# A change to a kernel

A Trainium2 kernel in Tile. Each change is traced through the code before it is run; then its result is given, and at the end why.

## The inputs

From the reference program:

~~~python
D_MODEL = 1024
BATCH = 1
SEQ = 256
DEPTH = 1
CONV_CH = D_MODEL // 2
CONV_WIDTH = 31
DA_HEADS = 4
DA_HEAD_DIM = 64
DA_V_DIM = 2 * DA_HEAD_DIM
ATTN_W = DA_HEADS * DA_V_DIM
N_BRANCH = 2
COL_CONV = 2 * CONV_CH
COL_Q = DA_HEADS * 2 * DA_HEAD_DIM
COL_K = DA_HEADS * 2 * DA_HEAD_DIM
COL_V = ATTN_W
COL_GATE = N_BRANCH * D_MODEL
IN_COLS = COL_CONV + COL_Q + COL_K + COL_V + COL_GATE
N_GROUPS = 4
EXPERTS_PER_GROUP = 8
N_EXPERTS = N_GROUPS * EXPERTS_PER_GROUP
TOP_K_IN_GROUP = 2
D_EXPERT = D_MODEL // 2
Q_BLOCK = 128
ROW_BLOCK = 128
EPS = 1e-6
HEAD_DIM = 64
GROUP_WIDTH = D_MODEL // 4
MIX_WIDTH = 4 * GROUP_WIDTH
N_GROUP_HEADS = GROUP_WIDTH // HEAD_DIM
SHORT_CONV_K = 3
DSWA_CONFIGS = ((128, 1), (512, 4), (2048, 16))
POOL_WINDOWS = (2, 4, 8, 16)
POOL_GROUP = GROUP_WIDTH // len(POOL_WINDOWS)
ROPE_THETA = 500000.0
ROPE_DIM = HEAD_DIM // 4
MEM_LEN = 256
XA_HEADS = 4
XA_HEAD_DIM = D_MODEL // XA_HEADS
D_FF = ((8 * D_MODEL // 3 + 127) // 128) * 128
def setup_inputs(seed=0):
    out = dict(first_inputs(seed))
    for name, value in second_inputs(seed + 1).items():
        if name != "x":
            out[name + "_2"] = value
    return out
def setup_inputs(seed=0):
    import zlib
    import numpy as np
    out = dict(_drawn_inputs(seed))
    spreads = {}
    factors = {'conv_ln_b': 2.8,
     'lambda_q1': 3.451,
     'b_router_group': 3.178,
     'b_router_expert': 3.179,
     'g_mix_2': 3.519,
     'b_forget_2': 64.0,
     'pool_scale_2': 8.0,
     'g_xa_2': 8.0,
     'g_mem_2': 8.0,
     'g_ffn_2': 18.015}
    for name, (base, spread) in spreads.items():
        noise = np.random.default_rng([zlib.crc32(name.encode()), seed]).standard_normal(out[name].shape)
        drawn = base * np.exp(spread * noise) if base else spread * noise
        out[name] = __import__('jax').numpy.asarray(drawn.astype(out[name].dtype))
    for name, factor in factors.items():
        out[name] = (out[name] * factor).astype(out[name].dtype)
    return out
~~~

## The kernel

This version passes the check below. Parts that the changes do not touch are left out, as marked.

~~~python
import math
from contextlib import ExitStack
import numpy as np
import concourse.bass as bass
import concourse.tile as tile
from concourse import mybir
from concourse.bass import ds
F32 = mybir.dt.float32
F32R = mybir.dt.float32r
I32 = mybir.dt.int32
AF = mybir.ActivationFunctionType
OP = mybir.AluOpType
AX = mybir.AxisListType
PSUM = bass.MemoryType.PSUM
P = 128
T = 256
D = 1024
KT = D // P
EPS = 1e-6
NEG = -1e30
N_EXP = 32
CAP = 32
CH = 4096
FF = 2816
NFF = FF // P
SLOTS = 23
K1 = 5
K2 = 6
RING = (8, 14, 19, 22, 7, 9, 14, 11)
KV_PLACE = {36: 2, 52: 2}
AHEAD = 3
LAG = 5
TAPS = 3
HEAD_STEP = 2
LAST = 14
NATURAL = 1
ATT = (2, 1)
LNY = (1, 1, 1, 1, 1, 1, 1)
SQ_ACT = 0
QN_ACT = 0
AHEAD_OF_LAST = (1, 4)
MEM_AT = 12
FILL = 1
MOE_KV = 8
MOE_AT = 6
RANK = 4
V_PLACE = 3
MIX_PART = 3
XA_PART = 4
FULL = [('w1', 8), ('w1', 9), ('w1', 11), ('w1', 13), ('w1', 15), ('w1', 17), ('w1', 19)]
NACT = 0
ACT_EVERY = 2
KV_EARLY = sum(KV_PLACE.values()) + MOE_KV
LAM_INIT = 0.8 - 0.6 * math.exp(-0.3 * 0)
class Cols:
    def __init__(self, spec):
        self.at = {}
        n = 0
        for name, w in spec:
            self.at[name] = (n, w)
            n += w
        self.n = n
PAR = Cols(
# ... lines 64 to 70 left out
CON = Cols(
# ... lines 72 to 77 left out
    def put(name, a):
        o, w = CON.at[name]
        c[:, o : o + w] = a
# ... lines 81 to 105 left out
def blocks_T(w, cols=P):
    k, n = w.shape
    b = w.reshape(k // P, P, n // cols, cols).transpose(1, 2, 0, 3)
    return b.reshape(P, -1)
def blocks_N(w):
    return w.reshape(KT, P, 512).transpose(1, 0, 2).reshape(P, -1)
def chunks(*parts):
    a = np.concatenate(parts, 1)
    n = a.shape[1] // 2048
    return np.ascontiguousarray(a.reshape(P, n, 2048).transpose(1, 0, 2))
def pack(x):
    f = {k: np.asarray(v) for k, v in x.items()}
    par = np.zeros((P, PAR.n), np.float32)
    def put(name, a):
        o, w = PAR.at[name]
        par[:, o : o + w] = a
    def chan(v):
        return v.reshape(-1, P).T
# ... lines 124 to 129 left out
    put("q_g", np.tile(f["q_norm_g"][0], 2)[:, None])
    put("k_g", np.tile(f["k_norm_g"][0], 2)[:, None])
# ... lines 132 to 143 left out
    o, _ = PAR.at["b_f"]
    par[:8, o] = np.tile(f["b_forget_2"][0], 2)
# ... lines 146 to 166 left out
    four = lambda a, k, n: a.reshape(8, 4, k, P, n, 512).transpose(0, 4, 2, 3, 1, 5).reshape(8, k * n, P, 2048)
    we = np.concatenate([four(eg, KT, 1), four(eu, KT, 1), four(ed, 4, 2)], 1)
    con, dil = pack_constants()
    arrays = {
# ... lines 171 to 184 left out
        "pos": np.ascontiguousarray(f["positions_2"][0].reshape(2, P).T),
        "we": we,
        "eye": np.ascontiguousarray(
            np.broadcast_to(np.eye(N_EXP, dtype=np.float32).reshape(N_EXP, 1, N_EXP), (N_EXP, P, N_EXP))
# ... lines 189 to 192 left out
    def __init__(self, at):
        self.at = at
    def __getitem__(self, index):
        return self.at(index[1])[:, index[2]]
class Net:
    def __init__(self, ctx, tc, io, out, probe=None):
        self.ctx, self.tc, self.nc, self.io, self.out = ctx, tc, tc.nc, io, out
        self.probe = probe or (lambda *a: None)
        self.uid = 0
        self.threads = []
        self.blocks = []
        self.splits = []
        self.staged = []
        self.before_rest = lambda: None
        self.filler = lambda: None
        self.horizon = 0
    def nm(self, base):
        self.uid += 1
        return f"{base}_{self.uid}"
    def t(self, pool, shape, tag, dt=F32, bufs=None):
        kw = {} if bufs is None else {"bufs": bufs}
        return pool.tile(shape, dt, tag=tag, name=self.nm(tag), **kw)
    def bank(self):
        return self.t(self.ps, [P, 512], "ps")
    def k1(self, dt=F32):
        return self.t(self.scratch, [P, T], "k1", dt, K1)
    def k2(self, dt=F32):
        return self.t(self.scratch, [P, 2 * T], "k2", dt, K2)
    def spawn(self, gen, delay=0):
        th = [gen, delay]
        self.threads.append(th)
        return th
    def after(self, delay, *fns):
        def run():
            for f in fns:
                f()
            return
            yield
        return self.spawn(run(), delay)
    def tick(self):
        for th in list(self.threads):
            if th[1] > 0:
                th[1] -= 1
                continue
            try:
                n = next(th[0])
                th[1] = (n or 1) - 1
            except StopIteration:
                self.threads.remove(th)
    def finish(self, *ths):
        while any(th in self.threads for th in ths):
            for th in ths:
                if th in self.threads:
                    try:
                        next(th[0])
                    except StopIteration:
                        self.threads.remove(th)
    def slot(self, dt=F32):
        i = self.free_slots.pop(0)
        return i, self.t(self.slots, [P, 2048], f"slot{i}", dt, 1)
    def again(self, slot, dt):
        i = slot[0]
        return i, self.t(self.slots, [P, 2048], f"slot{i}", dt, 1)
    def release(self, *slots):
        for s in slots:
            self.free_slots.append(s[0])
        self.pump()
    def load_next(self):
        key, src = self.coming.pop(0)
        s = self.slot()
        if key == ("w1", 0):
            for c in (slice(0, 1024), slice(1024, 2048)):
                self.nc.sync.dma_start(s[1][:, c], src[:, c])
        else:
            self.nc.sync.dma_start(s[1][:], src)
        self.loaded[key] = s
    def pump(self, limit=None):
        if limit is not None:
            self.limit = limit
        while self.coming and len(self.loaded) < self.limit and self.free_slots:
            self.load_next()
    def take(self, key):
        while key not in self.loaded:
            assert self.coming and self.free_slots, (key, len(self.loaded))
            self.load_next()
        return self.loaded[key][1]
    def done(self, key):
        self.release(self.loaded.pop(key))
    def queue(self, name, shapes):
        n = len(shapes)
        return [
            ((name, j // 2), j % 2, s, j % 2 == 1 or j == n - 1, (name == "wkv" and j < KV_EARLY) or (name, j) in FULL) for j, s in enumerate(shapes)
        ]
    def split_next(self):
        key, half, shape, last, full = self.blocks.pop(0)
        w = self.take(key)[:, half * 1024 : half * 1024 + 1024]
        r = lambda a: a.rearrange("p (k c) -> p k c", **dict(zip("kc", shape)))
        done = lambda: self.done(key) if last else None
        self.horizon -= 1
        if full:
            self.staged.append((None, (r(w),), done))
            return
        s = self.slot(F32R)
        hi, lo = s[1][:, :1024], s[1][:, 1024:]
        self.nc.scalar.activation(hi, w, AF.Copy)
        def low():
            self.nc.vector.tensor_tensor(lo, w, hi.bitcast(F32), OP.subtract)
            done()
        self.staged.append((low, (r(hi), r(lo)), lambda: self.release(s)))
    def complete(self):
        low, parts, release = self.staged.pop(0)
        if low:
            low()
        self.splits.append((parts, release))
    def next_block(self):
        self.fill_splits()
        if not self.splits:
            if not self.staged:
                self.split_next()
            self.complete()
        return self.splits.pop(0)
    def fill_splits(self):
        for _ in range(len(self.staged)):
            self.complete()
        while len(self.splits) + len(self.staged) < AHEAD + 1 and self.horizon > 0 and self.free_slots:
            self.split_next()
    def par(self, name, j=0, w=1):
        o, _ = PAR.at[name]
        return self.params[:, o + j : o + j + w]
    def con(self, name, j=0, w=None):
        o, n = CON.at[name]
        return self.consts[:, o + j : o + (n if w is None else j + w)]
# ... lines 325 to 331 left out
        for _ in range(3):
# ... lines 333 to 339 left out
    def stat(self, st, sq, first, last):
        for tt in range(2):
            self.nc.tensor.matmul(
                st[:, tt : tt + 1], sq[:, tt * P : tt * P + P], self.ones[:, :1],
                start=first and tt == 0, stop=last, skip_group_check=True,
            )
    def rstd(self, st, n, rn):
        v = self.t(self.sm, [P, 2], "var")
        self.nc.vector.tensor_scalar(v[:], st[:, :2], 1.0 / n, EPS, OP.mult, OP.add)
        y = self.rsqrt(v[:], 2)
        self.nc.vector.tensor_copy(rn[:], y[:])
        dg = self.k1()
        for tt in range(2):
            self.nc.vector.tensor_scalar(
                dg[:, tt * P : tt * P + P], self.ident[:], y[:, tt : tt + 1], None, OP.mult
            )
        return dg
    def spread(self, dg, rb):
        pb = self.bank()
        self.nc.tensor.matmul(pb[:, :T], self.ones[:], dg[:], start=True, stop=True)
        self.nc.scalar.activation(rb[:], pb[:, :T], AF.Copy)
    def hilo(self, hi, lo, src, scale=None):
        nc = self.nc
        if scale is None:
            nc.scalar.activation(hi, src, AF.Copy)
            nc.vector.tensor_tensor(lo, src, hi.bitcast(F32), OP.subtract)
        else:
            nc.scalar.activation(hi, src, AF.Copy, scale=scale)
            nc.vector.scalar_tensor_tensor(lo, src, scale, hi.bitcast(F32), OP.mult, OP.subtract)
    def mm3(self, out, l, r, start, stop, **kw):
        mm = self.nc.tensor.matmul
        mm(out, l[0], r[0], start=start, stop=False, **kw)
        mm(out, l[0], r[1], start=False, stop=False, **kw)
        mm(out, l[1], r[0], start=False, stop=stop, **kw)
    def projT(self, out, w, h, ks, col=0, start=None, stop=None):
        for k in ks:
            a = k == ks[0] if start is None else start and k == ks[0]
            z = k == ks[-1] if stop is None else stop and k == ks[-1]
            c = slice(col, col + P)
            if len(w) == 1:
                self.nc.tensor.matmul(out, w[0][:, k, c], h[2][:, k, :], start=a, stop=z)
            else:
                self.mm3(out, (w[0][:, k, c], w[1][:, k, c]), (h[0][:, k, :], h[1][:, k, :]), a, z)
    def nextT(self, out, h):
        w, release = self.next_block()
        self.projT(out, w, h, range(KT))
        release()
    def firstT(self, out, h):
        w, release = self.next_block()
        for n, (a, b) in enumerate(((0, 0), (0, 1), (1, 0))):
            for k in range(KT):
                self.nc.tensor.matmul(out, w[a][:, k, :], h[b][:, k, :], start=n + k == 0, stop=n == 2 and k == KT - 1)
        release()
    def partT(self, outs, h, first, rest):
        ws = []
        for o in outs:
            ws.append(self.next_block())
            self.projT(o, ws[-1][0], h, first, stop=False)
            yield None
        self.before_rest()
        for i, (o, (w, release)) in enumerate(zip(outs, ws)):
            self.projT(o, w, h, rest, start=False)
            release()
            yield i
# ... lines 404 to 418 left out
    def pair(self):
        s = [self.slot(F32R), self.slot(F32R)]
        return [a[1][:].rearrange("p (k t) -> p k t", t=T) for a in s], s
    def norm_begin(self, gname):
        n = type("Norm", (), {})()
        n.h, n.slots = self.pair()
        n.g = gname
        n.sum = self.t(self.sm, [P, T], "sq_sum", bufs=2)
        n.sq = {}
        n.rn = self.t(self.sm, [P, 2], "rn", bufs=3)
        n.rb = self.t(self.sm, [P, T], "rb", bufs=2)
        return n
    def norm_high(self, n, src, i):
        self.nc.scalar.activation(n.h[0][:, i, :], src, AF.Copy, scale=self.par(n.g, i))
        n.sq[i] = self.k1() if n.sq else n.sum
        self.nc.scalar.activation(n.sq[i][:], src, AF.Square)
    def norm_low(self, n, src, i):
        self.nc.vector.scalar_tensor_tensor(
            n.h[1][:, i, :], src, self.par(n.g, i), n.h[0][:, i, :].bitcast(F32), OP.mult, OP.subtract
        )
        if n.sq[i] is not n.sum:
            self.nc.vector.tensor_tensor(n.sum[:], n.sum[:], n.sq[i][:], OP.add)
    def norm_piece(self, n, src, i):
        self.norm_high(n, src, i)
        yield
        self.norm_low(n, src, i)
    def norm_end(self, n):
        st = self.bank()
        self.stat(st, n.sum, True, True)
        yield
        dg = self.rstd(st, D, n.rn)
        yield
        self.spread(dg, n.rb)
    def build(self):
        tc, nc, ctx = self.tc, self.nc, self.ctx
        pool = lambda n, b, **k: ctx.enter_context(tc.tile_pool(name=n, bufs=b, **k))
# ... lines 455 to 457 left out
        self.slots = pool("slots", 1)
        self.ps = pool("ps", 8, space=PSUM)
        self.free_slots = list(range(SLOTS))
        self.loaded = {}
        self.limit = 0
        self.xT = self.cp.tile([P, KT, T], F32, name="xT")
        self.params = self.cp.tile([P, PAR.n], F32, name="params")
        self.consts = self.cp.tile([P, CON.n], F32, name="consts")
        self.ident = self.cp.tile([P, P], F32, name="ident")
        self.ones = self.cp.tile([P, P], F32, name="ones")
# ... lines 468 to 480 left out
        at = 0
# ... lines 482 to 512 left out
    def block1(self):
        tc, nc = self.tc, self.nc
        mult = nc.vector.tensor_tensor
# ... lines 516 to 518 left out
        mm = nc.tensor.matmul
# ... lines 520 to 526 left out
        self.pos = cp.tile([P, 2], I32, name="pos")
# ... lines 528 to 535 left out
        for _ in range(2):
            self.split_next()
        for _ in range(2):
# ... lines 539 to 566 left out
        nlam = cp.tile([P, 1], F32, name="nlam")
        def prepare():
# ... lines 569 to 573 left out
            lam_s = cp.tile([P, 2], F32, name="lam_s")
# ... lines 575 to 586 left out
        def tap(i, j):
            a = acc[:, i, :]
            if j == 0:
                ts(a, y[:, i, 0:T], half_taps[:, i, 0:1], self.par("dw_b", i), OP.mult, OP.add)
            else:
                stt(a, y[:, i, j : j + T], half_taps[:, i, j : j + 1], a, OP.mult, OP.add)
# ... lines 593 to 595 left out
        def filler():
            if extra:
                extra.pop(0)()
            elif FILL:
                taps(1)
        self.filler = filler
        def taps(k):
            for _ in range(min(k, len(pending))):
                at = next((n for n, p in enumerate(pending) if p[0] != last[0]), 0)
                last[0] = pending[at][0]
                tap(*pending.pop(at))
                left[0] -= 1
        def convolve():
            while left[0] or added[0] < NACT:
                taps(TAPS)
                yield
# ... lines 612 to 641 left out
        waiting = []
# ... lines 643 to 656 left out
        def keys(i):
            for _ in range(4 * KV_PLACE.get(i, 0)):
                next(self.kv)
                self.tick()
# ... lines 661 to 663 left out
        ss = cp.tile([P, 2, 2, 8], F32, name="ss")
# ... lines 665 to 714 left out
        def keep_v():
            for tt in range(2):
                act(v[:, tt, :], pv[tt][:], AF.Copy)
        for b, _ in enumerate(self.projN(pv, h)):
# ... lines 719 to 724 left out
        s0 = cp.tile([P, 2, 4], F32, name="s0")
        def head(hd):
            mx, sums = self.t(self.sm, [P, 4], "mx"), self.t(self.sm, [P, 4], "sums")
            ps, pr = [], []
            for c in range(2):
                s = self.bank()
                rows = slice(64 * c, 64 * c + 64)
                mm(s[:, :P], qT[rows, hd, :P], kT[rows, hd, :P], start=True, stop=True)
                mm(s[:, P : P + T], qT[rows, hd, P:], kT[rows, hd, :], start=True, stop=True)
                ps.append(s)
            yield
            for c in range(2):
                m = self.k2()
                for tt, sl in halves:
# ... lines 739 to 741 left out
                    )
                pr.append(m)
            ts(mx[:], mx[:], -0.125, None, OP.mult)
            yield
# ... lines 746 to 757 left out
            yield
            pt = self.bank()
            for b in range(3):
                nc.tensor.transpose(pt[:, b * P : b * P + P], pr[0][:, b * P : b * P + P], ident)
            yield
            aT = self.k2()
            act(aT[:, :384], pt[:, :384], AF.Copy)
            yield
            if not po:
                po.extend([self.bank(), self.bank()])
            hs = slice(hd * P, hd * P + P)
            mm(po[0][:, hs], aT[:, 0:P], v[:, 0, hs], start=True, stop=True)
            mm(po[1][:, hs], aT[:, P : 2 * P], v[:, 0, hs], start=True, stop=False)
            mm(po[1][:, hs], aT[:, 2 * P : 3 * P], v[:, 1, hs], start=False, stop=True)
        os = cp.tile([P, 2, 4], F32, name="os")
        half_slot = lambda s: [s[1][:, 1024 * j : 1024 * j + 1024].rearrange("p (k t) -> p k t", t=T) for j in range(2)]
# ... lines 774 to 809 left out
        def layer_norm(c_hl):
# ... lines 811 to 816 left out
            def centre(i):
                mult(acc[:, i, :], acc[:, i, :], mu[:], OP.subtract)
# ... lines 819 to 839 left out
            for i in range(4):
                z, th = self.k1(), self.k1()
                act(z[:], acc[:, i, :], AF.Identity, scale=half_ln[:, i : i + 1], bias=half_ln[:, 4 + i : 5 + i])
                act(th[:], z[:], AF.Tanh)
                zs.append(z)
                ths.append(th)
            yield LNY[6]
            for i in range(4):
# ... lines 848 to 850 left out
        def gate_g(i, pg):
            act(gates(i), pg[:], AF.Tanh, scale=0.5)
        a_slot = c_slot = None
        def watch():
# ... lines 855 to 859 left out
            while a_slot is None or c_slot is None:
                if hd < 4 and wait == 0:
                    heads.append(self.spawn(head(hd)))
                    hd += 1
                    wait = HEAD_STEP
                wait = max(wait - 1, 0)
                if a_slot is None and hd == 4 and not any(t in self.threads for t in heads):
                    self.release(qk_slot)
                    a_slot = self.slot(F32R)
                    marks["att"] = self.spawn(attended(half_slot(a_slot)))
                if c_slot is None and conv not in self.threads:
                    self.release(y_slot)
                    c_slot = self.slot(F32R)
# ... lines 873 to 886 left out
        def finish(mark):
            while mark not in marks or marks[mark] in self.threads:
                self.tick()
        self.pump(RING[7])
        keys(36)
        finish("att")
# ... lines 893 to 899 left out
            def gate_a(q=q, pg=pg):
                for m in range(2):
                    g = gates(2 * q + m)
                    stt(g[:, T:], g[:, T:], 1.0, pg[:, m * T : m * T + T], OP.add, OP.mult)
# ... lines 904 to 910 left out
        def gate_c(q, pg):
            if q == 2:
                m_slots.append(self.again(g_slots[0], F32R))
            for m in range(2):
                g = gates(2 * q + m)
                stt(g[:, :T], g[:, :T], 1.0, pg[:, m * T : m * T + T], OP.add, OP.mult)
                mult(g[:, :T], g[:, :T], g[:, T:], OP.add)
            for m in range(2):
                i = 2 * q + m
                self.hilo(m_hl[0][:, i, :], m_hl[1][:, i, :], gates(i)[:, :T])
# ... lines 921 to 931 left out
        hg = self.hg = hg_slot[1][:].rearrange("p (k t) -> p k t", t=T)
        self.pump(RING[1])
        st = self.st_ffn = self.bank()
        pl = self.logits = self.bank()
        total = self.sq_total = self.t(self.sm, [P, T], "sq_sum", bufs=2)
        wr = self.par("w_r", 0, 288).rearrange("p (k c) -> p k c", c=36)
        def residual(i, pg):
# ... lines 939 to 947 left out
            if end:
                self.stat(st, total, True, False)
                self.stat(st, sq, False, True)
            elif i:
                mult(total[:], total[:], sq[:], OP.add)
            mm(pl[:36, :T], wr[:, i, :], hg[:, i, :], start=i == 0, stop=end)
        outs = []
        for i in range(2):
            b = self.bank()
            outs.append(b[:, :T])
        for i in self.partT(outs, m_hl, range(6), range(6, 8)):
            if i is not None:
# ... lines 960 to 968 left out
    def route(self, pool, raw, rn, res):
# ... lines 970 to 974 left out
        mm = nc.tensor.matmul
        stt = nc.vector.scalar_tensor_tensor
        buf, used = self.k2(), [0]
        def tl(shape):
            n = shape[1] * (shape[2] if len(shape) == 3 else 1)
            a = buf[:, used[0] : used[0] + n]
            used[0] += n
            return a.rearrange("p (t e) -> p t e", t=2) if len(shape) == 3 else a
        lg = tl([P, 2, 36])
        pl = self.bank()
        for tt in range(2):
            nc.tensor.transpose(pl[:, tt * 36 : tt * 36 + 36], raw[:36, tt * P : tt * P + P], self.ident[:36, :36])
        for tt in range(2):
# ... lines 988 to 991 left out
        def first_max(val, n, rev):
            m = tl([P, 2])
            k = tl([P, 2, n])
            km = tl([P, 2])
            oh = tl([P, 2, n])
            red(m[:], val, AX.X, OP.max)
            for tt in range(2):
                stt(k[:, tt, :], val[:, tt, :], m[:, tt : tt + 1], rev, OP.is_ge, OP.mult)
            red(km[:], k[:], AX.X, OP.max)
            tt_(oh[:], k[:], km[:].unsqueeze(2).to_broadcast([P, 2, n]), OP.is_equal)
            return m, oh
# ... lines 1003 to 1025 left out
        rk = pool.tile([P, 2, N_EXP], F32, name="rank")
        ts(rk[:], a[:], -1000.0, 1000.0, OP.mult, OP.add)
        stt(w1[:], w2[:], 1.0, gw[:], OP.add, OP.mult)
        nc.vector.reciprocal(w1[:], w1[:])
        ts(w1[:], w1[:], 0.5, None, OP.mult)
        tt_(w2[:], w2[:], w1[:], OP.mult)
        w = pool.tile([P, 2, N_EXP], F32, name="weight")
        for tt in range(2):
            ts(w[:, tt, :], o1[:, tt, :], w1[:, tt : tt + 1], None, OP.mult)
        for tt in range(2):
            stt(w[:, tt, :], o2[:, tt, :], w2[:, tt : tt + 1], w[:, tt, :], OP.mult, OP.add)
        yield RANK
        pr = self.bank()
        flat = a.rearrange("p t e -> p (t e)")
        mm(pr[:, 0:64], self.con("tri"), flat, start=True, stop=False, skip_group_check=True)
        mm(pr[:, 32:96], self.ones[:], flat, start=False, stop=False, skip_group_check=True)
        mm(pr[:, 64:96], self.ones[:], a[:, 0, :], start=False, stop=True, skip_group_check=True)
        cnt = pool.tile([P, N_EXP], I32, name="cnt")
        nc.vector.tensor_copy(cnt[:], pr[:, 64:96])
        cmax = pool.tile([P, 1], I32, name="cmax")
        red(cmax[:], cnt[:], AX.X, OP.max)
        tt_(rk[:], rk[:], pr[:, 0:64].rearrange("p (t e) -> p t e", t=2), OP.add)
        res["oh"] = self.one_hot(rk, 0)
        res.update(w=w, rk=rk, cnt=cnt, cmax=cmax)
    def overflow(self, h2, w, rk, cnt, cmax):
        tc, nc = self.tc, self.nc
        mm = nc.tensor.matmul
        pool = self.cp
        top = nc.values_load(cmax[0:1, 0:1], min_val=0, max_val=T)
        with tc.If(top > CAP):
            wo = pool.tile([P, 2, N_EXP], F32, name="w_over")
            nc.vector.scalar_tensor_tensor(wo[:], rk[:], float(CAP), w[:], OP.is_ge, OP.mult)
            with tc.For_i(0, 8, 1) as g:
                with tc.For_i(0, 4, 1) as e:
                    self.overflow_expert(h2, wo, cnt, g, e)
    def overflow_expert(self, h2, wo, cnt, g, e):
        tc, nc = self.tc, self.nc
        mm = nc.tensor.matmul
        pool = self.sm
        n = nc.values_load(cnt[0:1, ds(4 * g + e, 1)], min_val=0, max_val=T)
        with tc.If(n > CAP):
            one = pool.tile([P, 1, N_EXP], F32, name=self.nm("one"), tag="one", bufs=1)
            nc.sync.dma_start(one[:], self.io["eye"][ds(4 * g + e, 1)].rearrange("o p c -> p o c"))
            we = pool.tile([P, 2], F32, name=self.nm("we"), tag="over_w", bufs=1)
            sel = pool.tile([P, 2, N_EXP], F32, name=self.nm("sel"), tag="over_sel", bufs=1)
            nc.vector.tensor_tensor(sel[:], wo[:], one[:].to_broadcast([P, 2, N_EXP]), OP.mult)
            nc.vector.tensor_reduce(we[:], sel[:], AX.X, OP.add)
            def load(j):
                t = self.k2()
                nc.sync.dma_start(t[:], self.io["we"][ds(g, 1), j, :, ds(512 * e, 512)].rearrange("o p c -> p (o c)"))
                return t
            pgu = [[self.bank(), self.bank()] for _ in range(2)]
            for k in range(KT):
                pt, hk = self.bank(), self.k2()
                for tt in range(2):
                    nc.tensor.transpose(pt[:, tt * P : tt * P + P], h2[:, tt, k * P : k * P + P], self.ident[:])
                nc.vector.tensor_copy(hk[:, :T], pt[:, :T])
                for m in range(2):
                    t = load(8 * m + k)
                    for tt in range(2):
                        mm(pgu[m][tt][:], hk[:, tt * P : tt * P + P], t[:], start=k == 0, stop=k == 7)
            hT = [self.k2(), self.k2()]
            for tt in range(2):
                a, th = self.k2(), self.k2()
                nc.scalar.activation(a[:], pgu[0][tt][:], AF.Copy)
                nc.scalar.activation(th[:], a[:], AF.Tanh, scale=0.5)
                nc.vector.scalar_tensor_tensor(th[:], th[:], 1.0, a[:], OP.add, OP.mult)
                nc.vector.tensor_scalar(a[:], pgu[1][tt][:], we[:, tt : tt + 1], None, OP.mult)
                nc.vector.tensor_tensor(a[:], a[:], th[:], OP.mult)
                pt = self.bank()
                for f in range(4):
                    nc.tensor.transpose(pt[:, f * P : f * P + P], a[:, f * P : f * P + P], self.ident[:])
                nc.vector.tensor_copy(hT[tt][:], pt[:])
            for half in range(2):
                wd = [load(16 + 4 * half + f) for f in range(4)]
                for i in range(4):
                    py = self.bank()
                    for tt in range(2):
                        for f in range(4):
                            mm(
                                py[:, tt * P : tt * P + P], wd[f][:, i * P : i * P + P],
                                hT[tt][:, f * P : f * P + P], start=f == 0, stop=f == 3,
                            )
                    x = self.xT[:, 4 * half + i, :]
                    nc.vector.tensor_tensor(x, x, py[:, :T], OP.add)
    def angles(self, pool):
        nc = self.nc
        ts = nc.vector.tensor_scalar
        stt = nc.vector.scalar_tensor_tensor
        pf = pool.tile([P, 2], F32, name="posf")
        nc.vector.tensor_copy(pf[:], self.pos[:])
        a = pool.tile([P, 2, 8], F32, name="angle")
        nc.vector.tensor_tensor(
            a[:], self.con("ifreq").unsqueeze(1).to_broadcast([P, 2, 8]), pf[:].unsqueeze(2).to_broadcast([P, 2, 8]), OP.mult
        )
        res = []
        for name, shift in (("cos", 0.25), ("sin", 0.0)):
            n = pool.tile([P, 2, 8], F32, name=name + "_n")
            r = pool.tile([P, 2, 8], F32, name=name)
            ts(n[:], a[:], 1.0 / (2 * math.pi), shift, OP.mult, OP.add)
            ts(n[:], n[:], 12582912.0, None, OP.add)
            ts(n[:], n[:], -12582912.0, None, OP.add)
            stt(r[:], n[:], -6.28125, a[:], OP.mult, OP.add)
            stt(r[:], n[:], -0.00193500518798828125, r[:], OP.mult, OP.add)
            stt(r[:], n[:], -3.0199159819567e-07, r[:], OP.mult, OP.add)
            if shift:
                ts(r[:], r[:], math.pi / 2, None, OP.add)
            ts(r[:], r[:], 3.1415925, -3.1415925, OP.min, OP.max)
            nc.scalar.activation(r[:], r[:], AF.Sin)
            res.append(r)
        return res
    def memory_norm(self):
        nc = self.nc
        slot, nat = self.mem_slot, nat = self.slot(), self.slot()
# ... lines 1140 to 1144 left out
        ss = self.cp.tile([P, 2], F32, name="mem_ss")
        for tt in range(2):
# ... lines 1147 to 1149 left out
        self.mem_rn = self.cp.tile([P, 2], F32, name="mem_rn")
        self.mem_rb = self.cp.tile([P, T], F32, name="mem_rb")
# ... lines 1152 to 1157 left out
    def memory_keys(self):
# ... lines 1159 to 1180 left out
        def keep(n, outs):
            for tt in range(2):
                nc.scalar.activation(
                    self.mv[:, tt, n * 512 : n * 512 + 512], outs[tt][:], AF.Copy, scale=self.mem_rn[:, tt : tt + 1]
                )
        self.mv_slot = self.slot()
        self.mv = self.mv_slot[1][:].rearrange("p (a d) -> p a d", a=2)
        for n in range(2):
            outs = [self.bank(), self.bank()]
            for b in range(4):
                w, release = self.next_block()
                for j in range(2):
                    k = 2 * b + j
                    for tt in range(2):
# ... lines 1195 to 1198 left out
                        else:
                            self.mm3(
                                outs[tt][:], [a[:, k, ts] for a in self.mem_hl], [a[:, j, :] for a in w], **kw
                            )
                        if not (j and tt):
                            yield
                release()
# ... lines 1206 to 1209 left out
    def memory_split(self):
        self.mem_hl, self.mem_slots = self.pair()
        for q in range(4):
            self.hilo(*[a[:, 2 * q : 2 * q + 2, :] for a in self.mem_hl], self.mem[:, 2 * q : 2 * q + 2, :])
        self.release(self.mem_slot)
    def one_hot(self, rk, g):
        oh = self.k1()
        self.nc.vector.tensor_tensor(
            oh[:].rearrange("p (t e r) -> p t e r", t=2, e=4),
            rk[:, :, 4 * g : 4 * g + 4].unsqueeze(3).to_broadcast([P, 2, 4, CAP]),
            self.con("iota").unsqueeze(1).unsqueeze(1).to_broadcast([P, 2, 4, CAP]), OP.is_equal,
        )
        return oh
    def experts(self):
        tc, nc = self.tc, self.nc
        mm = nc.tensor.matmul
# ... lines 1226 to 1232 left out
        h2_slot = self.slot()
        h2 = h2_slot[1][:].rearrange("p (a d) -> p a d", a=2)
        res = {}
        def routing():
            raw = self.k1()
            act(raw[:36, :], self.logits[:36, :T], AF.Copy)
            rn = self.t(self.sm, [P, 2], "rn", bufs=3)
            v = self.t(self.sm, [P, 2], "var")
            nc.vector.tensor_scalar(v[:], self.st_ffn[:, :2], 1.0 / D, EPS, OP.mult, OP.add)
            nc.vector.tensor_copy(rn[:], self.rsqrt(v[:], 2)[:])
            res["rn"] = rn
            yield
            yield from self.route(self.cp, raw, rn, res)
        def natural():
            for q in range(4):
                tt, c = q // 2, 4 * (q % 2)
                pt = self.bank()
                for j in range(4):
                    nc.tensor.transpose(pt[:, j * P : j * P + P], hg[:, c + j, tt * P : tt * P + P], ident)
                act(h2[:, tt, c * P : c * P + 512], pt[:], AF.Copy, scale=res["rn"][:, tt : tt + 1])
                if q < 3:
                    yield
            self.release(self.hg_slot)
        self.pump(RING[2])
        self.spawn(routing(), 1)
        for i in range(4 * KV_PLACE[52]):
            next(self.kv)
            self.tick()
            if i == NATURAL:
                nat = self.spawn(natural())
        self.finish(*self.threads)
        w, rk = res["w"], res["rk"]
        self.overflow(h2, w, rk, res["cnt"], res["cmax"])
        def one_hots(g):
            es = slice(4 * g, 4 * g + 4)
            oh = self.one_hot(rk, g) if g else res["oh"]
            ohw = self.k1()
            four = lambda a: a[:].rearrange("p (t e r) -> p t e r", t=2, e=4)
            tt_(four(ohw), four(oh), w[:, :, es].unsqueeze(3).to_broadcast([P, 2, 4, CAP]), OP.mult)
            return oh, ohw
        flat = lambda a, tt: a[:, tt * P : tt * P + P]
        def gather_half(oh, q):
            pg = self.bank()
            for j in range(4):
                k = 4 * q + j
                for tt in range(2):
                    mm(pg[:, j * P : j * P + P], h2[:, tt, k * P : k * P + P], flat(oh, tt), start=tt == 0, stop=tt == 1)
            x = self.k2()
            act(x[:], pg[:], AF.Copy)
            return x
        def gather_back(ohw):
            ps = self.bank()
            for tt in range(2):
                nc.tensor.transpose(ps[:, tt * P : tt * P + P], flat(ohw, tt), ident)
            back = self.k1()
            act(back[:], ps[:, :T], AF.Copy)
            return back
        def gather(g):
            oh, ohw = one_hots(g)
            xg = [gather_half(oh, q) for q in range(2)]
            return xg, gather_back(ohw)
        self.pump(RING[3])
        def down(g, j):
            n, f = j // 4, j % 4
            t = self.take(("e", g, 16 + j))
            for e in range(4):
                mm(
                    pd[n][32 * e : 32 * e + 32, :], hT[:, f * P + 32 * e : f * P + 32 * e + 32],
                    t[:, 512 * e : 512 * e + 512], start=f == 0, stop=f == 3,
                )
            self.done(("e", g, 16 + j))
        for g in range(8):
            if g:
                xg, back = nxt
            else:
                oh, ohw = one_hots(0)
                xg = [gather_half(oh, 0)]
            pgu = [self.bank(), self.bank()]
            if g == MOE_AT:
                self.pump(LAST)
            for j in range(16):
                m, k = j // 8, j % 8
                if g == 0 and j == 4:
                    xg.append(gather_half(oh, 1))
                    back = gather_back(ohw)
                t = self.take(("e", g, j))
                for e in range(4):
                    mm(
                        pgu[m][32 * e : 32 * e + 32, :], xg[k // 4][:, k % 4 * P + 32 * e : k % 4 * P + 32 * e + 32],
                        t[:, 512 * e : 512 * e + 512], start=k == 0, stop=k == 7,
                    )
                self.done(("e", g, j))
            th = self.k2()
            act(th[:], pgu[0][:], AF.Tanh, scale=0.5)
            stt(th[:], th[:], 1.0, pgu[0][:], OP.add, OP.mult)
            tt_(th[:], th[:], pgu[1][:], OP.mult)
            if g < 7:
                nxt = gather(g + 1)
            pt = self.bank()
            for f in range(4):
                nc.tensor.transpose(pt[:, f * P : f * P + P], th[:, f * P : f * P + P], ident)
            hT = self.k2()
            act(hT[:], pt[:], AF.Copy)
            pd = [self.bank(), self.bank()]
            if g == 7:
                self.release(h2_slot)
                self.pump(RING[4])
                break
            if g == MOE_AT:
                for _ in range(4 * MOE_KV):
                    next(self.kv)
                    self.tick()
                self.memory_split()
# ... lines 1346 to 1349 left out
            for n in range(2):
                yb = self.k2()
                act(yb[:], pd[n][:], AF.Copy)
                for q in range(2):
                    py = self.bank()
                    for i in range(2):
                        c = (2 * q + i) * P
                        mm(py[:, i * T : i * T + T], yb[:, c : c + P], back[:], start=True, stop=True)
                    s = slice((2 * n + q) * 512, (2 * n + q) * 512 + 512)
                    tt_(xflat[:, s], xflat[:, s], py[:], OP.add)
        n2 = self.n_mix = self.norm_begin("g_mix")
        def back_half(n):
            yb = self.k2()
            act(yb[:], pd[n][:], AF.Copy)
            yield
            pys = []
            for q in range(2):
                py = self.bank()
                for i in range(2):
                    c = 2 * q + i
                    mm(py[:, i * T : i * T + T], yb[:, c * P : c * P + P], back[:], start=True, stop=True)
                pys.append(py)
            yield
            for q in range(2):
                s = slice((2 * n + q) * 512, (2 * n + q) * 512 + 512)
                tt_(xflat[:, s], xflat[:, s], pys[q][:], OP.add)
            ks = range(4 * n, 4 * n + 4)
            for k in ks:
                self.norm_high(n2, xT[:, k, :], k)
            for k in ks:
                self.norm_low(n2, xT[:, k, :], k)
        for j in range(8):
# ... lines 1382 to 1397 left out
    def block2(self):
        self.mixers()
        self.pump(RING[5])
        self.cross()
        self.pump(RING[6])
        self.feed_forward()
    def conv3(self, y, u, taps):
        stt = self.nc.vector.scalar_tensor_tensor
        self.nc.scalar.activation(y, u, AF.Copy, scale=taps[:, 2:3])
        yield
        stt(y[:, 1:], u[:, : T - 1], taps[:, 1:2], y[:, 1:], OP.mult, OP.add)
        stt(y[:, 2:], u[:, : T - 2], taps[:, 0:1], y[:, 2:], OP.mult, OP.add)
# ... lines 1410 to 1413 left out
        def residual(i, o):
            nc.vector.tensor_tensor(xT[:, i, :], o, xT[:, i, :], OP.add)
            yield from self.norm_piece(n, xT[:, i, :], i)
# ... lines 1417 to 1428 left out
    def mixers(self):
        nc = self.nc
        mm = nc.tensor.matmul
# ... lines 1432 to 1470 left out
        for b, _ in enumerate(self.projN(pq, h)):
# ... lines 1472 to 1475 left out
        def keep_v():
            for tt in range(2):
                act(v[:, tt, :], pv[tt][:], AF.Copy, scale=rn[:, tt : tt + 1])
# ... lines 1479 to 1517 left out
        den = cp.tile([P, 2, 8], F32, name="den")
        def attend(kind, hd):
# ... lines 1520 to 1524 left out
            last = kind == 0
            mm(s[:, :P], q[:, :P], k[:, :P], start=True, stop=last)
            if kind:
                mm(s[:, :P], left[:, :P], right[hd][:, :P], start=False, stop=True)
            mm(s[:, P : P + T], q[:, P:], k, start=True, stop=last)
            if kind:
                mm(s[:, P : P + T], left[:, P:], right[hd], start=False, stop=True)
            yield
            p = self.k2()
# ... lines 1534 to 1543 left out
            if not kind:
                for tt, sl in halves:
                    stt(p[:, sl], p[:, sl], 1.0, dil[:, T:][:, sl], OP.mult, OP.mult, accum_out=den[:, tt, j : j + 1])
                yield
            pt = self.bank()
            for b in range(3):
                nc.tensor.transpose(pt[:, b * P : b * P + P], p[:, b * P : b * P + P], ident)
            yield
            pT = self.k2()
            act(pT[:, :384], pt[:, :384], AF.Copy)
            yield
            if not po:
                po.extend([self.bank(), self.bank()])
            cs = slice(64 * j, 64 * j + 64)
            mm(po[0][:, cs], pT[:, 0:P], v[:, 0, cs], start=True, stop=True)
            mm(po[1][:, cs], pT[:, P : 2 * P], v[:, 0, cs], start=True, stop=False)
            mm(po[1][:, cs], pT[:, 2 * P : 3 * P], v[:, 1, cs], start=False, stop=True)
        for b, _ in enumerate(self.projN(pv, h)):
            if b == 0:
# ... lines 1563 to 1568 left out
        for j in range(4):
# ... lines 1570 to 1574 left out
            if j < 3:
                heads.append(self.spawn(attend(0, j + 1)))
            self.tick()
        m_hl, m_slots = self.pair()
        m_hi, m_lo = m_hl
        def means(i, pp):
# ... lines 1581 to 1599 left out
            yield
            py = self.bank()
            for g in range(2):
                rows = slice(64 * g, 64 * g + 64)
                mm(py[rows, :T], self.par("w_pool", 64 * i, 64)[rows], zp[rows, :], start=True, stop=True)
            yield
            act(m_hi[:, 6 + i, :], py[:, :T], AF.Copy, scale=self.par("p_scale", i))
            yield
            stt(m_lo[:, 6 + i, :], py[:, :T], self.par("p_scale", i), m_hi[:, 6 + i, :].bitcast(F32), OP.mult, OP.subtract)
        self.finish(fg)
        shorts = []
        for i in range(2):
# ... lines 1612 to 1614 left out
            self.nextT(o, h)
            shorts.append(self.spawn(means(i, o)))
            heads.append(self.spawn(attend(1, i)))
            self.tick()
        def short(i, pa, pc):
# ... lines 1620 to 1636 left out
        for i in range(2):
            pa = self.bank()
            self.nextT(pa[:, :T], h)
            heads.append(self.spawn(attend(1, 2 + i)))
            self.tick()
            self.nextT(pa[:, T:], h)
# ... lines 1643 to 1670 left out
        for _ in self.kv:
            self.tick()
        while any(th in self.threads for th in shorts):
            self.tick()
        self.release(*n.slots)
        def first_products():
            self.n_xa = self.project(m_hl, "g_xa", MIX_PART, (0, 1, 6, 7), (2, 3, 4, 5))
# ... lines 1678 to 1684 left out
        mm = nc.tensor.matmul
# ... lines 1686 to 1750 left out
        while any(th in self.threads for th in heads[:3]):
# ... lines 1752 to 1794 left out
        def raise_(j):
            pu = self.bank()
            for m in range(2):
                self.nextT(pu[:, m * T : m * T + T], h)
                if j == 0 and m == 0:
                    self.spawn(self.norm_end(n))
                if m == 1:
                    ths.append(self.spawn(gated(j, pu), 1 if j == 0 else 0))
                self.tick()
        def take_pairs(js):
            ws, fh = [], []
            for j in js:
                ws.append(self.next_block())
                self.finish(ths[j])
                fh.append(fs.pop(j))
            return ws, fh
        def products(js, ws, fh, tt):
            t = slice(tt * P, tt * P + P)
            for c in range(2):
                s = slice(c * 512, c * 512 + 512)
                for j, (w, _), f in zip(js, ws, fh):
                    self.mm3(acc[tt][c][:], (f[:, 0, t], f[:, 1, t]), (w[0][:, 0, s], w[1][:, 0, s]), j == 0, j == NFF - 1)
        def lower(j):
            ws, fh = take_pairs([j])
            for tt in range(2):
                products([j], ws, fh, tt)
            ws[0][1]()
            self.tick()
# ... lines 1823 to 1826 left out
        def by_token():
            for q in range(4):
                tt, c = q // 2, 4 * (q % 2)
                pt = self.bank()
                for j in range(4):
                    nc.tensor.transpose(pt[:, j * P : j * P + P], xT[:, c + j, tt * P : tt * P + P], self.ident[:])
                yield
                act(xn[:, tt, c * P : c * P + 512], pt[:], AF.Copy)
                yield
# ... lines 1836 to 1862 left out
        for tt in range(2):
            products(js, ws, fh, tt)
            ending(tt)
def trainium_kernel(tc, io, out, probe=None):
    with ExitStack() as ctx:
        Net(ctx, tc, io, out, probe).build()
def kernel(**inputs):
# ... lines 1870 to 1873 left out
    io = {
        n[3:-5]: nc.dram_tensor(n, a.shape, mybir.dt.from_np(a.dtype), kind="ExternalInput").ap()
        for n, a in arrays.items()
    }
    out = nc.dram_tensor("out_0_dram", (T, D), F32, kind="ExternalOutput").ap()
# ... lines 1879 to 1883 left out
~~~

## The check

Each version is built for the chip and then run in the instruction-level simulator with its race detector on. The run must end, and the outputs must be finite and agree with the reference within bounds. A version can fail by a data race, a semaphore race, a deadlock, NaN or inf, wrong values, a read of memory that it has not written, or a refusal by the build. The simulator fills memory that was never written with NaN and refuses most reads of bytes that still belong to an earlier tile. Tile gives a tile its slot at its first write; tiles of one tag take their slots in the order in which the code first writes them, while other ready work may be reordered; a deadlock over slots is found when the kernel is built.

## Change 1, to the kernel above

~~~diff
--- before.py
+++ after.py
@@ -33,6 +33,7 @@
 TAPS = 3
 HEAD_STEP = 2
 LAST = 14
+BRANCH_AT = 8
 NATURAL = 1
 ATT = (2, 1)
 LNY = (1, 1, 1, 1, 1, 1, 1)
@@ -1051,7 +1052,9 @@
         tc, nc = self.tc, self.nc
         mm = nc.tensor.matmul
         pool = self.cp
-        top = nc.values_load(cmax[0:1, 0:1], min_val=0, max_val=T)
+        top = nc.values_load(
+            cmax[0:1, 0:1], min_val=0, max_val=T, skip_runtime_bounds_check_because="a count of some of the 256 tokens"
+        )
         with tc.If(top > CAP):
             wo = pool.tile([P, 2, N_EXP], F32, name="w_over")
             nc.vector.scalar_tensor_tensor(wo[:], rk[:], float(CAP), w[:], OP.is_ge, OP.mult)
@@ -1070,44 +1073,41 @@
             sel = pool.tile([P, 2, N_EXP], F32, name=self.nm("sel"), tag="over_sel", bufs=1)
             nc.vector.tensor_tensor(sel[:], wo[:], one[:].to_broadcast([P, 2, N_EXP]), OP.mult)
             nc.vector.tensor_reduce(we[:], sel[:], AX.X, OP.add)
-            def load(j):
-                t = self.k2()
+            ks, banks, pt = [self.k2() for _ in range(4)], [self.bank() for _ in range(4)], self.bank()
+            def load(j, t):
                 nc.sync.dma_start(t[:], self.io["we"][ds(g, 1), j, :, ds(512 * e, 512)].rearrange("o p c -> p (o c)"))
                 return t
-            pgu = [[self.bank(), self.bank()] for _ in range(2)]
             for k in range(KT):
-                pt, hk = self.bank(), self.k2()
+                hk = ks[k % 2]
                 for tt in range(2):
                     nc.tensor.transpose(pt[:, tt * P : tt * P + P], h2[:, tt, k * P : k * P + P], self.ident[:])
                 nc.vector.tensor_copy(hk[:, :T], pt[:, :T])
                 for m in range(2):
-                    t = load(8 * m + k)
+                    t = load(8 * m + k, ks[2 + m])
                     for tt in range(2):
-                        mm(pgu[m][tt][:], hk[:, tt * P : tt * P + P], t[:], start=k == 0, stop=k == 7)
-            hT = [self.k2(), self.k2()]
-            for tt in range(2):
-                a, th = self.k2(), self.k2()
-                nc.scalar.activation(a[:], pgu[0][tt][:], AF.Copy)
+                        mm(banks[2 * m + tt][:], hk[:, tt * P : tt * P + P], t[:], start=k == 0, stop=k == 7)
+            hT, a, th = ks[:2], ks[2], ks[3]
+            for tt in range(2):
+                nc.scalar.activation(a[:], banks[tt][:], AF.Copy)
                 nc.scalar.activation(th[:], a[:], AF.Tanh, scale=0.5)
                 nc.vector.scalar_tensor_tensor(th[:], th[:], 1.0, a[:], OP.add, OP.mult)
-                nc.vector.tensor_scalar(a[:], pgu[1][tt][:], we[:, tt : tt + 1], None, OP.mult)
+                nc.vector.tensor_scalar(a[:], banks[2 + tt][:], we[:, tt : tt + 1], None, OP.mult)
                 nc.vector.tensor_tensor(a[:], a[:], th[:], OP.mult)
-                pt = self.bank()
                 for f in range(4):
                     nc.tensor.transpose(pt[:, f * P : f * P + P], a[:, f * P : f * P + P], self.ident[:])
                 nc.vector.tensor_copy(hT[tt][:], pt[:])
             for half in range(2):
-                wd = [load(16 + 4 * half + f) for f in range(4)]
+                for f in range(4):
+                    wd = load(16 + 4 * half + f, ks[2 + f % 2])
+                    for i in range(4):
+                        for tt in range(2):
+                            mm(
+                                banks[i][:, tt * P : tt * P + P], wd[:, i * P : i * P + P], hT[tt][:, f * P : f * P + P],
+                                start=f + tt == 0, stop=f == 3, skip_group_check=True,
+                            )
                 for i in range(4):
-                    py = self.bank()
-                    for tt in range(2):
-                        for f in range(4):
-                            mm(
-                                py[:, tt * P : tt * P + P], wd[f][:, i * P : i * P + P],
-                                hT[tt][:, f * P : f * P + P], start=f == 0, stop=f == 3,
-                            )
                     x = self.xT[:, 4 * half + i, :]
-                    nc.vector.tensor_tensor(x, x, py[:, :T], OP.add)
+                    nc.vector.tensor_tensor(x, x, banks[i][:, :T], OP.add)
     def angles(self, pool):
         nc = self.nc
         ts = nc.vector.tensor_scalar
@@ -1262,7 +1262,6 @@
                 nat = self.spawn(natural())
         self.finish(*self.threads)
         w, rk = res["w"], res["rk"]
-        self.overflow(h2, w, rk, res["cnt"], res["cmax"])
         def one_hots(g):
             es = slice(4 * g, 4 * g + 4)
             oh = self.one_hot(rk, g) if g else res["oh"]
@@ -1291,7 +1290,7 @@
             oh, ohw = one_hots(g)
             xg = [gather_half(oh, q) for q in range(2)]
             return xg, gather_back(ohw)
-        self.pump(RING[3])
+        self.limit = 0
         def down(g, j):
             n, f = j // 4, j % 4
             t = self.take(("e", g, 16 + j))
@@ -1307,7 +1306,9 @@
             else:
                 oh, ohw = one_hots(0)
                 xg = [gather_half(oh, 0)]
-            pgu = [self.bank(), self.bank()]
+            pgu = [self.bank()]
+            if g:
+                pgu.append(self.bank())
             if g == MOE_AT:
                 self.pump(LAST)
             for j in range(16):
@@ -1315,6 +1316,10 @@
                 if g == 0 and j == 4:
                     xg.append(gather_half(oh, 1))
                     back = gather_back(ohw)
+                if g == 0 and j == BRANCH_AT:
+                    self.overflow(h2, w, rk, res["cnt"], res["cmax"])
+                    self.pump(RING[3])
+                    pgu.append(self.bank())
                 t = self.take(("e", g, j))
                 for e in range(4):
                     mm(
~~~

### Trace

1. The hunks in order.
 - Constants: adds `BRANCH_AT = 8`.
 - `overflow`: `values_load` of `cmax[0:1, 0:1]` gains the keyword `skip_runtime_bounds_check_because`.
 - `overflow_expert`: four `k2` tiles `ks`, four `ps` tiles `banks` and one `pt` replace the fresh tiles. `load` takes its target. The down product is reordered with f outermost, and its start flag becomes `f + tt == 0`.
 - `experts`: the call of `overflow` before the loop is removed.
 - `experts`: `self.pump(RING[3])` becomes `self.limit = 0`.
 - `experts`: `pgu` holds one bank at first for g = 0 and two for g > 0.
 - `experts`: at g = 0, j = 8 it calls `overflow`, pumps 22 and appends the second bank.

2. Does `pgu[m]` exist at each use? `m = j // 8`. For g = 0, j = 0..7 gives m = 0, which is `pgu[0]`. At j = 8 the append runs before `mm(pgu[m]...)`, so `pgu[1]` exists with k = 0 and start true. j = 15 gives m = 1, k = 7 and stop. For g = 1 and g = 7 both banks exist before the loop. The Tanh, the multiply by `pgu[0]` and the multiply by `pgu[1]` come after j = 15. The indices hold.

3. Does the pool of six `k2` slots suffice at the new place? `xg[0]` is written before the loop and `xg[1]` at j = 4. Both are read again for m = 1, so two are held across the branch. `ks` adds four, and 2 + 4 = 6 = K2. Is a seventh alive? The route buffer's last printed reader is in `routing`, which `self.finish(*self.threads)` drained; `w`, `rk`, `cnt` and `cmax` are pool tiles of their own. `one_hot`, `ohw` and `back` use `k1`. `memory_keys` is partly left out. The old branch held `hT` (2) and `wd` (4) together, six tiles, in the same generator state, since no `next(self.kv)` runs between the old place and the new one. That demand could be met only with no `k2` held by the generator. The sum closes at exactly six.

4. In what order do the `ks` tiles take slots? The first writes are `ks[0]` (copy, k = 0), `ks[2]` (load, m = 0), `ks[3]` (load, m = 1) and `ks[1]` (copy, k = 1). None waits for another's release, because six slots cover all live tiles. No cycle arises.

5. PSUM banks. Held over the branch: `pgu[0]`. The gather banks are read by `act(x[:], pg[:], ...)` and `act(back[:], ps[:, :T], ...)`, after which they are free. `self.logits` and `self.st_ffn` had their last printed reads in `routing`. The branch adds 4 + 1, which makes six of eight. The suspended `self.kv` may hold some. Its value part uses two at a time; its key part is left out. Two more would give eight, still the limit. The second `pgu` bank is deferred until after the branch, so it adds nothing inside.

6. Gate and up products inside the branch. Trip k = 0: transposes put two 128-column blocks in `pt`, the Vector copy fills `ks[0][:, :256]`, a load fills `ks[2]` and two products start `banks[0]` and `banks[1]`. Another load fills `ks[3]` for `banks[2]` and `banks[3]`. k = 3 uses `ks[1]`, while `ks[2]` and `ks[3]` are refilled. k = 7 uses `ks[1]` and stops. The old `pgu[m][tt]` maps to `banks[2 * m + tt]`. Refilling `ks[2]` must wait for the products that read it, and rewriting `pt` must wait for the copy; these are tracked tile accesses, so Tile draws the waits. A transpose into `pt` cannot clear bits of another bank, since `pt` is its own tile.

7. Activation stage. `hT, a, th = ks[:2], ks[2], ks[3]`. For tt = 0, `a` reads `banks[0]`, `th` is the Tanh of `a` plus one times `a`, then `a` becomes `banks[2]` times `we` and times `th`. Four transposes fill all 512 columns of `pt`, and `hT[0][:]` is written whole. For tt = 1, `banks[1]` and `banks[3]` are read and `hT[1]` is written whole. The rewrite of `a` follows the transposes that read it. Each Vector operation has at most one PSUM tensor input. No `hk` remnant survives, because all 512 columns of both `hT` tiles are rewritten.

8. Down stage and its flags. Half 0, f = 0, loads `ks[2]`. For i = 0, tt = 0 start is true: bits of the whole bank are cleared and columns 0:128 are overwritten. For tt = 1 start is false: bits of columns 128:256 are clear, so they are overwritten too. The Trainium skill's PSUM page gives this as the idiom for two groups on disjoint columns of one bank. Would f = 1 clear anything? `f + tt` is 1 or more, so it adds. f = 3 adds the last term. i = 3 uses `banks[3]` the same way. Half 1 begins with start true again, after the `xT` addition has read the bank. The old f-inside loop computed the same four-term sum.

9. The loads of the down stage: f = 0, 1, 2, 3 go to `ks[2]`, `ks[3]`, `ks[2]`, `ks[3]`. f = 2 overwrites what eight products of f = 0 read, and the tracked dependency holds that DMA back. `ks[2]` as `a` was last read by the tt = 1 transposes, which are tracked as well.

10. Can the ring starve with `self.limit = 0`? `done` releases a slot and `pump` loads nothing. `take(("e", 0, j))` uses what RING[2] = 19 brought in, or calls `load_next` itself if a slot is free. Skipping the old pump leaves at least as many slots free as before. At j = 8 the limit returns to 22, and the pump refills from the same `coming` list. g = 6 and `memory_split` therefore see the same bookkeeping.

11. Does the move change the meaning of `xT`, `h2` or `w`? The branch reads `h2`, whose four quarters `natural` wrote before `finish`, and it is released only at g = 7. `xT` is updated in the branch and next at the end of g = 0 through `xflat`. Additions commute up to rounding. Nothing printed in j = 0..15 of g = 0 reads `xT`.

12. Values carried over the branch: `pgu[0]` is complete at j = 7, and the branch's starts reach only other banks. Two live tiles never share a bank, so its finished sums survive. `xg`, `back` and in-flight weight slots are separate live tiles. The back-edge barriers of `For_i` stall work but do not alter these bytes.

13. The new keyword of `values_load`. Could it admit a bad value? `cmax` is the maximum of token counts, from 0 to 256, and is only compared with `CAP`. Column `cnt` feeds the per-expert test, whose check remains. Whether the builder accepts the keyword is not shown; it is written as a reasoned argument and gives no ground for a refusal.

14. Weighing: no certain fault appears. The riskiest new access is the set of `ks` tiles taken while both `xg` tiles live; `[self.k2() for _ in range(4)]` closes it at 2 + 4 = 6. The shared-bank accumulation is closed by `start=f + tt == 0`. Remaining doubt lies in the unseen bank use of `memory_keys` and in the keyword. The forecast is a pass.

Verdict before the run: it passes the check (chance of passing: 84 in 100).

### Result

The version passed the check. It also gave the right result on a Trainium2 chip.

## Why change 1 passed

A near version deadlocked:

~~~text
DeadlockException: Deadlock detected!
Tile ps_304_2398 (needed by I-2346, BassTileConditionalBlock from kernel.py::1058) is waiting for a slot of tag 'ps' of pool 'ps' (bufs=8); only 1 of that tag's slots is held (by ps_291_2289), but this control-flow block can't start until as many are free as its body uses.
If the tiles on a line above must be live at the same time, raise bufs= for their tag or give some of them another tag.
  line 1885, in kernel: with tile.TileContext(nc) as tc:
~~~

From that version to this one:

~~~diff
--- before.py
+++ after.py
@@ -1074,43 +1074,39 @@
             nc.vector.tensor_tensor(sel[:], wo[:], one[:].to_broadcast([P, 2, N_EXP]), OP.mult)
             nc.vector.tensor_reduce(we[:], sel[:], AX.X, OP.add)
-            def load(j):
-                t = self.k2()
+            ks, banks, pt = [self.k2() for _ in range(4)], [self.bank() for _ in range(4)], self.bank()
+            def load(j, t):
                 nc.sync.dma_start(t[:], self.io["we"][ds(g, 1), j, :, ds(512 * e, 512)].rearrange("o p c -> p (o c)"))
                 return t
-            pgu = [[self.bank(), self.bank()] for _ in range(2)]
             for k in range(KT):
-                pt, hk = self.bank(), self.k2()
+                hk = ks[k % 2]
                 for tt in range(2):
                     nc.tensor.transpose(pt[:, tt * P : tt * P + P], h2[:, tt, k * P : k * P + P], self.ident[:])
                 nc.vector.tensor_copy(hk[:, :T], pt[:, :T])
                 for m in range(2):
-                    t = load(8 * m + k)
+                    t = load(8 * m + k, ks[2 + m])
                     for tt in range(2):
-                        mm(pgu[m][tt][:], hk[:, tt * P : tt * P + P], t[:], start=k == 0, stop=k == 7)
-            hT = [self.k2(), self.k2()]
-            for tt in range(2):
-                a, th = self.k2(), self.k2()
-                nc.scalar.activation(a[:], pgu[0][tt][:], AF.Copy)
+                        mm(banks[2 * m + tt][:], hk[:, tt * P : tt * P + P], t[:], start=k == 0, stop=k == 7)
+            hT, a, th = ks[:2], ks[2], ks[3]
+            for tt in range(2):
+                nc.scalar.activation(a[:], banks[tt][:], AF.Copy)
                 nc.scalar.activation(th[:], a[:], AF.Tanh, scale=0.5)
                 nc.vector.scalar_tensor_tensor(th[:], th[:], 1.0, a[:], OP.add, OP.mult)
-                nc.vector.tensor_scalar(a[:], pgu[1][tt][:], we[:, tt : tt + 1], None, OP.mult)
+                nc.vector.tensor_scalar(a[:], banks[2 + tt][:], we[:, tt : tt + 1], None, OP.mult)
                 nc.vector.tensor_tensor(a[:], a[:], th[:], OP.mult)
-                pt = self.bank()
                 for f in range(4):
                     nc.tensor.transpose(pt[:, f * P : f * P + P], a[:, f * P : f * P + P], self.ident[:])
                 nc.vector.tensor_copy(hT[tt][:], pt[:])
             for half in range(2):
-                pys = [self.bank() for _ in range(4)]
                 for f in range(4):
-                    wd = load(16 + 4 * half + f)
+                    wd = load(16 + 4 * half + f, ks[2 + f % 2])
                     for i in range(4):
                         for tt in range(2):
                             mm(
-                                pys[i][:, tt * P : tt * P + P], wd[:, i * P : i * P + P], hT[tt][:, f * P : f * P + P],
+                                banks[i][:, tt * P : tt * P + P], wd[:, i * P : i * P + P], hT[tt][:, f * P : f * P + P],
                                 start=f + tt == 0, stop=f == 3, skip_group_check=True,
                             )
                 for i in range(4):
                     x = self.xT[:, 4 * half + i, :]
-                    nc.vector.tensor_tensor(x, x, pys[i][:, :T], OP.add)
+                    nc.vector.tensor_tensor(x, x, banks[i][:, :T], OP.add)
     def angles(self, pool):
         nc = self.nc
@@ -1311,5 +1307,7 @@
                 oh, ohw = one_hots(0)
                 xg = [gather_half(oh, 0)]
-            pgu = [self.bank(), self.bank()]
+            pgu = [self.bank()]
+            if g:
+                pgu.append(self.bank())
             if g == MOE_AT:
                 self.pump(LAST)
@@ -1322,4 +1320,5 @@
                     self.overflow(h2, w, rk, res["cnt"], res["cmax"])
                     self.pump(RING[3])
+                    pgu.append(self.bank())
                 t = self.take(("e", g, j))
                 for e in range(4):
~~~

The easiest place to break was tile slots, because the branch now runs at g = 0, j = 8 while `pgu[0]` and both `xg` tiles must survive. The message gives the rule: a control-flow block starts only when as many slots of a tag are free as its body uses.

The near version's body took a fresh `pt` per k and per tt, and fresh `pys` per half. That is 4 + 8 + 2 + 8 = 22 `ps` tiles by the code. With one slot held and seven free the block still could not start, so it asked for all eight. The held one was ps_291_2289, likely `pgu[0]`, whose products (j = 0 to 7) all come before the branch and whose readers come after j = 15. The block waited for it, and its last reader stands after the block.

Now `banks` and `pt` are the whole PSUM use: 1 + 4 + 1 = 6 of 8. The four `ks` tiles do the same for `k2`: 2 held + 4 = 6 = `K2`. No message shows a `k2` failure for fresh loads there.

In the opening kernel the same style of fresh tiles passed because the call stood before `pgu` and `xg` were written. Deferring the second `pgu` bank is not isolated: the message counts only one slot held even without it. Reusing banks keeps values right through `start=f + tt == 0`, the disjoint-column idiom of the Trainium skill's PSUM page.

The trace in hindsight. Steps 3 and 5 decided it, with 2 + 4 = 6 `k2` tiles and 1 + 4 + 1 = 6 banks. The gap is the rule: step 5 counts tiles live together, while the message says the block needs as many free slots as its body uses. By live count the near version's down stage, one held bank plus four `pys`, would also look safe. Step 5 left a doubt on banks held by the suspended `self.kv`, which rests on left-out lines of `memory_keys`. The message's single holder answers it for the near version, and the pass settles that the slots suffice here. The pass also settles the keyword doubt of step 13.

To carry over. When a conditional block moves to where tiles of its tags that its body does not use are held across it, add those held tiles to all the slots the block's body uses, rather than to its peak of live tiles, and compare with `bufs`.
